# A change to a kernel

A Trainium2 kernel in raw Bass. Each change is traced through the code before it is run; then its result is given, and at the end why.

## The inputs

From the reference program:

~~~python
D_MODEL = 1024
BATCH = 1
SEQ = 256
DEPTH = 1
D_MIX = D_MODEL
ATT_HEADS = 8
ATT_HEAD_DIM = 64
ATT_WIDTH = ATT_HEADS * ATT_HEAD_DIM
DILATED_PATTERNS = ((128, 1), (512, 4), (2048, 16))
Q_BLOCK = 128
ROPE_THETA = 10000.0
GLA_HEADS = 4
GLA_KEY_DIM = 64
GLA_VAL_DIM = 128
GLA_KEY_WIDTH = GLA_HEADS * GLA_KEY_DIM
GLA_VAL_WIDTH = GLA_HEADS * GLA_VAL_DIM
GLA_GATE_RANK = 16
GLA_GATE_NORMALIZER = 16.0
GLA_CHUNK = 64
IN_SPLITS = (ATT_WIDTH, ATT_WIDTH, ATT_WIDTH, GLA_KEY_WIDTH, GLA_KEY_WIDTH,
             GLA_VAL_WIDTH, GLA_VAL_WIDTH, GLA_GATE_RANK)
D_IN = sum(IN_SPLITS)
N_EXPERTS = 32
TOP_K = 4
D_FF = D_MODEL
SWIGLU_LIMIT = 7.0
SWIGLU_ALPHA = 1.702
MOE_BLOCK = 128
NORM_EPS = 1e-6
N_MOD = 6
DN_HEADS = 4
DN_HEAD_DIM = 128
DN_WIDTH = DN_HEADS * DN_HEAD_DIM
DN_CONV = 4
DN_CHUNK = 64
MB_HEADS = 8
MB_HEAD_DIM = 64
MB_WIDTH = MB_HEADS * MB_HEAD_DIM
MB_BLOCK = 256
MB_TOPK = 3
MB_QCHUNK = 32
N_BRANCH = 2
DEPTH_3 = 2
CHUNK = 64
HGRN_BLOCK = 16
A_DK = 128
def setup_inputs(seed=0):
    out = dict(first_inputs(seed))
    for name, value in second_inputs(seed + 1).items():
        if name != "x":
            out[name + "_2"] = value
    for name, value in third_inputs(seed + 2).items():
        if name != "x":
            out[name + "_3"] = value
    return out
def setup_inputs(seed=0):
    import zlib
    import numpy as np
    out = dict(_drawn_inputs(seed))
    spreads = {}
    factors = {'b_gate': 2.745,
     'router_b': 2.98,
     'b_gate_up': 7.382,
     'b_down': 8.0,
     'g_post_ffn': 3.481,
     'g_pre_2': 5.869,
     'g_post_2': 8.0,
     'dn_norm_g_2': 8.0,
     'norm_mix_g_3': 6.987,
     'norm_ffn_g_3': 7.462,
     'hgrn_norm_g_3': 8.0,
     'odd_conv_b_3': 200.0,
     'odd_norm_g_3': 200.0,
     'ffn_conv_b_3': 8.0,
     'final_g_3': 21.263,
     'odd_conv_w_3': 3.844}
    for name, (base, spread) in spreads.items():
        noise = np.random.default_rng([zlib.crc32(name.encode()), seed]).standard_normal(out[name].shape)
        drawn = base * np.exp(spread * noise) if base else spread * noise
        out[name] = jnp.asarray(drawn.astype(out[name].dtype))
    for name, factor in factors.items():
        out[name] = (out[name] * factor).astype(out[name].dtype)
    return out
~~~

## The kernel

This version passes the check below. Parts that the changes do not touch are left out, as marked.

~~~python
from contextlib import ExitStack
import numpy as np
import concourse.bass as bass
from concourse import mybir
ALU = mybir.AluOpType
ACT = mybir.ActivationFunctionType
F32 = mybir.dt.float32
U32 = mybir.dt.uint32
I32 = mybir.dt.int32
AX = mybir.AxisListType
ADD, SUB, MUL, MAX, MIN = ALU.add, ALU.subtract, ALU.mult, ALU.max, ALU.min
D = 1024
# ... lines 13 to 20 left out
    same = (p // 64) == (f // 64)
# ... lines 22 to 52 left out
    at, cols, n = {}, [], 0
    for name, v in c.items():
        v = np.ascontiguousarray(v, dtype=np.float32)
        at[name] = (n, n + v.shape[1])
        n += v.shape[1]
        cols.append(v)
    return at, np.concatenate(cols, axis=1)
# ... lines 60 to 86 left out
class Tally:
    def __init__(self, sem, at):
        self.sem, self.at, self.n = sem, at, 0
    def __call__(self, *key):
        self.n += 1
        if key:
            self.at.made[key] = (self.sem, self.n)
        return self.sem, 1
    @property
    def now(self):
        return self.sem, self.n
    def name(self, *key):
        self.at.made[key] = (self.sem, self.n)
    def leave(self, *key):
        left = self.at.gone.setdefault(key, [])
        if (self.sem, self.n) not in left:
            left.append((self.sem, self.n))
class Banks:
    def __init__(self, ps, at, lo=0, hi=8):
        self.ps, self.at, self.lo, self.n, self.k = ps, at, lo, hi - lo, 0
        self.user, self.held = [()] * (hi - lo), set()
    def take(self, e, *key, hold=False):
        while self.k % self.n in self.held:
            self.k += 1
        i = self.k % self.n
        self.k += 1
        due = {}
        for user in self.user[i]:
            for sem, n in self.at.leavers(*user):
                due[sem.name] = max(due.get(sem.name, (0, sem)), (n, sem), key=lambda d: d[0])
        for n, sem in due.values():
            e.wait_ge(sem, n)
        self.user[i] = (("bank",) + key,)
        self.at.made[("bank", self.at.variant) + key] = self.lo + i
        if hold:
            self.held.add(i)
        return self.ps[:, self.lo + i, :]
# ... lines 124 to 127 left out
class Ring:
    def __init__(self, slots, sems, at, n):
        self.slots, self.sems, self.at, self.k, self.turn = slots, sems, at, 0, list(range(n))
        self.user, self.uses = [None] * len(slots), [0] * len(slots)
# ... lines 132 to 136 left out
    def fetch(self, e, src, n, *key, first=None):
        i = self.turn[self.k % len(self.turn)]
        self.k += 1
        if self.user[i] is not None:
            for sem, v in self.at.leavers(*self.user[i]):
                e.wait_ge(sem, v)
        elif i >= 4:
            e.wait_ge(*first[i])
        self.user[i] = ("w",) + key
# ... lines 146 to 156 left out
class Dry:
# ... lines 158 to 162 left out
    sem_inc = value_load = If = Else = op
# ... lines 164 to 173 left out
def cols(i):
    return slice(i * 128, i * 128 + 128)
# ... lines 176 to 180 left out
def memory(nc, ctx):
    n = [0]
    def sb(name, shape, dt=F32, c=ctx):
        n[0] += 1
        return c.enter_context(nc.sbuf_tensor(f"{name}_{n[0]}", shape, dt))
# ... lines 186 to 193 left out
    m.X = sb("X", [128, 2, D])
    m.MOD = sb("MOD", [128, 14, 8])
    m.GR = sb("GR", [128, 5, D])
    m.AUX = sb("AUX", [128, 4 * D])
    m.AC2 = m.AUX[:, 0:2 * D].rearrange("p (a n) -> p a n", a=4)
    m.GB, m.ROW = m.AUX[:, 2 * D:3 * D], m.AUX[0:1, 3 * D:4 * D]
# ... lines 200 to 203 left out
    with ExitStack() as ph:
        f = m.first = Mem()
        f.XN, f.HT = sb("XN", [128, 2, D], c=ph), sb("HT", [128, 8, 256], c=ph)
# ... lines 207 to 214 left out
        f.O = sb("O", [128, 2, D], c=ph)
        with ExitStack() as pa:
            f.att_s = sb("att_s", [128, 8, 384], c=pa)
            f.att_p = sb("att_p", [128, 4, 256], c=pa)
            f.att_m = sb("att_m", [128, 4, 8], c=pa)
        f.keT = sb("keT", [128, 2, 256], c=ph)
        f.AT = sb("AT", [128, 8, 128], c=ph)
        f.S = sb("S", [128, 4, 2, 128], c=ph)
    with ExitStack() as ph:
        f = m.moe = Mem()
        f.XN, f.HT = sb("XN2", [128, 2, D], c=ph), sb("HT2", [128, 8, 256], c=ph)
# ... lines 226 to 234 stand in the diff
        f.A1 = sb("A1", [128, D], c=ph)
        f.BD = f.AT[0:32, :, :].rearrange("p k n -> p (k n)")
        m.SLOTS.append(sb("w7", [128, 4096], c=ph)[:, :])
    with ExitStack() as ph:
        f = m.second = Mem()
        f.XN, f.HT = sb("XN3", [128, 2, D], c=ph), sb("HT3", [128, 8, 256], c=ph)
        f.O, f.zd = sb("O3", [128, 2, D], c=ph), sb("zd", [128, 2, 512], c=ph)
        f.CO, f.BG, f.AD = sb("CO", [128, 12, 256], c=ph), sb("BG", [128, 2, 8], c=ph), sb("AD", [128, 8], c=ph)
        f.zm, f.GC = sb("zm", [128, 2, 512], c=ph), sb("GC", [128, 2, 4, 4], c=ph)
        with ExitStack() as pm:
# ... lines 245 to 258 left out
    with ExitStack() as ph:
        f = m.even = Mem()
        f.XN, f.HT = sb("XE3", [128, 2, D], c=ph), sb("HE3", [128, 8, 256], c=ph)
# ... lines 262 to 285 left out
def build(nc, T, out):
    at_c, _ = const_table()
    with ExitStack() as ctx:
        m = memory(nc, ctx)
        ps = ctx.enter_context(nc.psum_tensor("ps", [128, 8, 512], F32))
# ... lines 291 to 303 left out
def programs(T, out, m, ps, sems, slots, at_c, at):
    pe, act, dve, pool = (Tally(sems[x], at) for x in (
        "psum_ready", "scalar_written", "vector_written", "gpsimd_written"))
    bank = Banks(ps, at)
    ring = Ring(m.SLOTS, slots, at, 4)
    X, MOD, GR, AC2, st, CT, VT, CS, EPSC = m.X, m.MOD, m.GR, m.AC2, m.st, m.CT, m.VT, m.CS, m.EPSC
    def C(name, a=0, b=None):
        lo, hi = at_c[name]
        return CT[:, lo + a:(hi if b is None else lo + b)]
    def V(name, j=0, k=1):
        return VT[:, VAT[name] + j:VAT[name] + j + k]
    ident, ones = C("ident"), C("ones")
# ... lines 316 to 321 left out
    def own(e, tally):
        if tally.n:
            e.wait_ge(*tally.now)
    def end(tally, who, stage):
        tally.name("end", stage, who)
    def join(e, stage):
        for who in ENGINES:
            sem, n = at("end", stage, who)
            if n:
                e.wait_ge(sem, n)
# ... lines 332 to 356 left out
    def start_act(e):
# ... lines 358 to 363 left out
        for i, (dst, src, cleared) in enumerate(vector_pieces(0)):
            if i == N_PIECES[0] // 2:
                e.wait_ge(*at("c turned"))
# ... lines 367 to 377 left out
        for i in range(0, NV, 4):
            n = min(4, NV - i)
            e.wait_ge(*at("vectors turned", i))
# ... lines 381 to 387 left out
        e.wait_ge(*at("ada rows", 3))
        spread_act(e, 8, CSB)
        inputs_landed(e)
    def spread_act(e, ccol, dst):
        e.wait_ge(*at("spread cleared"))
        e.activation(dst[:, :, 0:1], CS[:, ccol:ccol + 8].unsqueeze(2), ACT.Copy).then_inc(*act("spread", ccol))
    def first_put_act(e, k):
        e.wait_ge(*at("first", "f", k))
        for j in range(k, k + 2):
            e.activation(m.first.HT[:, j, :], half(j, "first", "f"), ACT.Identity, bias=MOD[:, 0, j:j + 1],
                         scale=MOD[:, 1, j:j + 1]).then_inc(*act())
# ... lines 399 to 405 left out
    def start_pe(e):
        e.wait_ge(sems["first_consts_landed"], 64)
        b = bank.take(e, "c")
        e.transpose(b[:, 0:24], VC, ident[0:24, 0:24]).then_inc(*pe("c turned"))
# ... lines 410 to 416 left out
        for i in range(0, NV, 4):
# ... lines 418 to 420 left out
            ins.then_inc(*pe("vectors turned", i))
# ... lines 422 to 432 left out
    def start_dve(e):
# ... lines 434 to 441 left out
        for i in range(2):
            e.tensor_scalar(m.first.XN[:, i, :], X[:, i, :], st[:, i:i + 1], None, MUL).then_inc(*dve("first", "xn"))
# ... lines 444 to 485 left out
        kind, _, _, _, j, (bias, gain, _), r = ADA[n]
# ... lines 487 to 494 left out
    ROW_BEFORE, ROWS_LANDED, before, landed = {}, {}, None, 0
# ... lines 496 to 509 left out
    def ada_acc_dve(e, n, ks=range(8), lo=0):
# ... lines 511 to 519 left out
        for k in ks:
            acc = AC2[:, 2 * i + k % 2, lo:]
# ... lines 522 to 538 left out
    def ada_sum_pe(e, n):
# ... lines 540 to 547 left out
        elif kind == "moe":
            rows = slice(64 * (j % 2), 64 * (j % 2) + 64)
# ... lines 550 to 576 left out
    def ada_put_dve(e, n):
# ... lines 578 to 580 left out
        if kind == "cols":
            bias, g, slot = rest
# ... lines 583 to 598 left out
        if kind == "moe":
            rows = slice(64 * (j % 2), 64 * (j % 2) + 64)
# ... lines 601 to 717 left out
    def out_pe(e, tag, parts, OT, step=None, between=None):
        for hf in range(2):
            bs = [bank.take(e, tag, hf, t, hold=True) for t in range(2)]
# ... lines 721 to 741 left out
    def squares_act(e, base, t, hf, src, scratch, *to):
# ... lines 743 to 748 left out
        else:
            own(e, act)
            e.activation(st[:, base + 8 + t:base + 9 + t], st[:, base + 2 + t:base + 3 + t], ACT.Sqrt,
                         bias=st[:, base + 4 + t:base + 5 + t], scale=1.0 / D).then_inc(*act(*to))
    def x_squares_act(e, f, tag, t):
        for hf in range(2):
# ... lines 755 to 760 left out
        for hf in range(2):
# ... lines 762 to 767 left out
        for hf in range(2):
# ... lines 769 to 773 left out
    def norm_put_act(e, f, tag, slot, t, hf):
        e.wait_ge(*at(tag, "n", t, hf))
        e.wait_ge(*at(tag, "mod"))
        for k in range(4 * hf, 4 * hf + 4):
            e.activation(f.HT[:, k, cols(t)], bank(tag, "n", t, hf)[:, cols(k - 4 * hf)], ACT.Identity,
                         bias=MOD[:, 2 * slot, k:k + 1], scale=MOD[:, 2 * slot + 1, k:k + 1]).then_inc(*act())
# ... lines 780 to 797 left out
    def gated_norm_dve(e, o, row, f, tag, slot, between=()):
        for hf, t in ((0, 0), (0, 1), (1, 0)):
# ... lines 800 to 824 left out
        for hf in range(2):
# ... lines 826 to 828 left out
    def post_norm_dve(e, o, row, f, tag, slot, between=(), last=None, parts=((0, 0), (0, 1), (1, 0))):
        for hf, t in parts:
# ... lines 831 to 835 left out
        for hf in ((1,) if len(parts) == 3 else (0, 1)):
# ... lines 837 to 849 left out
        for hf, t in parts:
            post_part_act(e, o, scratch, hf, t)
        x_squares_act(e, f, tag, 0)
        for hf in ((1,) if len(parts) == 3 else (0, 1)):
# ... lines 854 to 857 left out
    def attention_pe(e, tag, f, qT, kT, v, PT, piece):
        s = 0
        for t in range(2):
            nk, c0 = 128 * (t + 1), 0 if t == 0 else 128
            for g in range(2):
                bs = [bank.take(e, tag, "s", t, g, par) for par in range(2)]
# ... lines 864 to 905 left out
    def attention_dve(e, tag, f, mask, PT, O, step=None):
        for t in range(2):
            nk, c0 = 128 * (t + 1), 0 if t == 0 else 128
            mx = f.att_m
# ... lines 910 to 939 left out
        e.activation(r, r, ACT.Sqrt, bias=EPSC[:, :], scale=1.0 / 128).then_inc(*act(tag, "root"))
# ... lines 941 to 1009 left out
        ins = tok_pe(e, bank("out1", hf, t), w, hf * 512, 512, F1.HT, t, 4 * part, part == 0, part == 1)
# ... lines 1011 to 1037 left out
    def first_pe(e):
# ... lines 1039 to 1077 left out
        for t in range(2):
            bs = [bank.take(e, "gla", t, par) for par in range(2)]
# ... lines 1080 to 1087 left out
        for n in range(3):
            t, c0 = n // 2, 64 * (n % 2)
            bs = [bank.take(e, "glu", n, par) for par in range(2)]
# ... lines 1091 to 1098 left out
        for t in range(2):
            bs = [bank.take(e, "glo", t, par) for par in range(2)]
# ... lines 1101 to 1142 left out
    def first_act(e):
        bb, la, qd, ki, ke = (flat3(x) for x in (F1.bb, F1.la, F1.qd, F1.ki, F1.ke))
        last = F1.bb[:, :, :].rearrange("p a (n c) -> p (a n) c", c=64)[:, :, 63]
# ... lines 1146 to 1150 left out
        e.activation(bb, bb, ACT.Ln, bias=1.0).then_inc(*act("softplus1"))
# ... lines 1152 to 1197 left out
    def first_dve(e):
# ... lines 1199 to 1214 left out
        for j in range(2):
            e.tensor_tensor_scan(F1.bb[:, j, :], C("R64"), F1.la[:, j, :], 0.0, MUL, ADD).then_inc(*dve("bb"))
# ... lines 1217 to 1252 left out
        e.memset(F1.AT[:, :, :], 0.0).then_inc(*dve())
# ... lines 1254 to 1272 left out
        for t in range(2):
            G = F1.XN[:, t, 0:512]
# ... lines 1275 to 1299 left out
    FM = m.moe
# ... lines 1301 to 1305 left out
    wide = {"pe": Tally(sems["psum_ready_wide"], at), "act": Tally(sems["scalar_written_wide"], at),
            "dve": Tally(sems["vector_written_wide"], at), "pool": None}
    n_bias = [0]
    gu_bank, bank2 = Banks(ps, at, 0, 4), Banks(ps, at, 4, 8)
    def members(x):
        return (2 * x[1], 2 * x[1] + 1) if x[0] == "pair" else (x[1],)
    def side(x):
        return x[1] % 2 if x[0] == "pair" else 0
    def before(x, n=1):
# ... lines 1315 to 1326 left out
                    ring.fetch(e, gu_tile(ex_, h, kh), 4, "gu", ex_, h, kh, x[0], first=first)
        for d in range(2):
            for ex_ in members(x):
                ring.fetch(e, down_tile(ex_, d), 2, "down", ex_, d, x[0], first=first)
    def bias_act(e, x):
        after(e, before(x), "bias")
        for j, ex_ in enumerate(members(x)):
            e.dma_start(FM.BR[32 * j:32 * j + 1, :], T["b_gate_up"][0:1, ex_, :]).then_inc(sems["bias_rows_landed"], 16)
            n_bias[0] += 16
        at.made[(x, "rows")] = (sems["bias_rows_landed"], n_bias[0])
    def bias_pool(e, x):
        after(e, before(x), "act", 3)
        e.wait_ge(*at(x, "rows"))
        for j in reversed(range(len(members(x)))):
            n = 128 if j == len(members(x)) - 1 else 64
            own(e, pool)
            e.partition_broadcast(FM.BB[0:n, :], FM.BR[32 * j:32 * j + 1, :], n).then_inc(*pool(x, "bias"))
    def gather_dve(e, x):
        es, PG = members(x), FM.PG
        own(e, dve)
        own(e, wide["dve"])
        if x[0] == "pair":
            shape = [128, 2, 2, 64]
            v = [PG[:, s, :, :].rearrange("p t (e s) -> p t e s", e=2) for s in range(2)]
            io = iota[:, 0:64].unsqueeze(1).unsqueeze(1).broadcast_to(shape)
            e.tensor_tensor(v[0], io, FM.rk[:, :, es[0]:es[0] + 2].unsqueeze(3).broadcast_to(shape), ALU.is_equal).then_inc(*dve())
            own(e, dve)
            e.tensor_tensor(v[1], v[0], FM.G[:, :, es[0]:es[0] + 2].unsqueeze(3).broadcast_to(shape), MUL).then_inc(*dve(x, "pg"))
            return
        for t in range(2):
            e.tensor_scalar(PG[:, 0, t, :], iota, 128.0, FM.rk[:, t, es[0]:es[0] + 1], ADD, ALU.is_equal).then_inc(*dve())
            own(e, dve)
            e.tensor_scalar(PG[:, 1, t, :], PG[:, 0, t, :], FM.G[:, t, es[0]:es[0] + 1], None, MUL).then_inc(*dve(x, "pg"))
    def gather_pe(e, x):
        e.wait_ge(*at(x, "pg"))
        for k in range(0, 8, 4):
# ... lines 1363 to 1367 left out
            ins.then_inc(*pe(x, "xe", k))
# ... lines 1369 to 1371 left out
        ins.then_inc(*pe(x, "pg turned"))
    def gather_act(e, x):
        i, old = side(x), before(x, 2 if x[0] == "pair" else 1)
        after(e, old, "gu", 3)
        for k in range(0, 8, 4):
            e.wait_ge(*at(x, "xe", k))
            for j in range(4):
                e.activation(FM.XE[:, i, k + j, :], bank(x, "xe", k)[:, cols(j)], ACT.Identity, bias=MOD[:, 2, k + j:k + j + 1],
                             scale=MOD[:, 3, k + j:k + j + 1]).then_inc(*act(x, "xe out"))
            act.leave("bank", x, "xe", k)
        after(e, old, "scattered")
        e.wait_ge(*at(x, "pg turned"))
        e.activation(FM.PGT[:, i, :], bank(x, "pgt")[:, 0:256], ACT.Copy).then_inc(*act(x, "pgt"))
        act.leave("bank", x, "pgt")
    def gate_up_pe(e, x, h, kh):
        es = members(x)
        n = 128 // len(es)
        if kh == 0:
            if h == 0:
                e.wait_ge(*at(x, "xe out"))
            for q in (2 * h, 2 * h + 1):
                gu_bank.take(e, x, "gu", q)
        for ex_ in es:
            e.wait_ge(*at("w", "gu", ex_, h, kh, x[0]))
        for q in (2 * h, 2 * h + 1):
            b = bank(x, "gu", q)
            for k in range(4):
                for j, ex_ in enumerate(es):
                    ins = e.matmul(b[j * n:j * n + n, :], FM.XE[:, side(x), 4 * kh + k, j * n:j * n + n],
                                   ring.tile(512, 1024, "gu", ex_, h, kh, x[0])[:, k, 512 * (q % 2):512 * (q % 2) + 512],
                                   start=kh == 0 and k == 0, stop=kh == 1 and k == 3, skip_group_check=True)
            if kh == 1:
                ins.then_inc(*pe(x, "gu", q))
            elif q % 2:
                ins.then_inc(*pe())
        for ex_ in es:
            pe.leave("w", "gu", ex_, h, kh, x[0])
    def clamped_dve(e, u, tally, x, key, to, bank_key):
        v = FM.T1[:, :].rearrange("p (n a) -> p n a", a=2)
        e.tensor_scalar(v[:, :, 0], u[:, :, 0], 7.0, None, MIN).then_inc(*tally(x, "min", *key))
        e.tensor_scalar(v[:, :, 1], u[:, :, 1], 7.0, -7.0, MIN, MAX).then_inc(*tally())
        if bank_key:
            tally.leave("bank", *bank_key)
        own(e, tally)
# ... lines 1416 to 1423 stand in the diff
        e.wait_ge(*at(x, "gu", q))
        if q == 0:
            e.wait_ge(*at(x, "bias"))
        e.tensor_tensor(FM.T1[:, :], bank(x, "gu", q), FM.BB[:, q * 512:q * 512 + 512], ADD).then_inc(*dve())
        dve.leave("bank", x, "gu", q)
        own(e, dve)
        if q == 0:
            after(e, before(x), "turned", 1)
        clamped_dve(e, FM.T1[:, :].rearrange("p (n a) -> p n a", a=2), dve, x, (q,), A_[:, q * 256:q * 256 + 256], None)
    def gate_up_act(e, x, *key):
        e.wait_ge(*at(x, "min", *key))
        v = FM.T1[:, :].rearrange("p (n a) -> p n a", a=2)
        e.activation(FM.T2[:, :], v[:, :, 0], ACT.Sigmoid, scale=1.702).then_inc(*(wide["act"] if len(key) > 1 else act)(x, "sig", *key))
    def expert_turn_pe(e, x, d):
        e.wait_ge(*at(x, "act", 2 * d + 1))
        b = bank2.take(e, x, "turned", d)
        for j in range(4):
            ins = e.transpose(b[:, cols(j)], A_[:, cols(4 * d + j)], ident)
        ins.then_inc(*pe(x, "turned", d))
    def expert_turn_act(e, x, d):
        if d == 0:
            after(e, before(x), "down", 1)
        e.wait_ge(*at(x, "turned", d))
        e.activation(FM.AT[:, 4 * d:4 * d + 4, :].rearrange("p k n -> p (k n)"), bank(x, "turned", d), ACT.Copy).then_inc(
            *act(x, "at", d))
        act.leave("bank", x, "turned", d)
    def down_pe(e, x, d, ks):
        es = members(x)
        n = 128 // len(es)
        if ks[0] == 0:
# ... lines 1454 to 1457 left out
            for ex_ in es:
                e.wait_ge(*at("w", "down", ex_, d, x[0]))
        for hf in range(2):
            b = bank(x, "down", hf)
            for k in ks:
                for j, ex_ in enumerate(es):
                    ins = e.matmul(b[j * n:j * n + n, :], FM.AT[:, 4 * d + k, j * n:j * n + n],
                                   ring.tile(512, 1024, "down", ex_, d, x[0])[:, k, 512 * hf:512 * hf + 512],
                                   start=d == 0 and k == 0, stop=d == 1 and k == 3, skip_group_check=True)
            if ks[-1] == 3 and d == 1:
                ins.then_inc(*pe(x, "down", hf))
                bank2.drop(x, "down", hf)
            elif ks[-1] == 3 and hf == 1:
                ins.then_inc(*pe())
        if ks[-1] == 3:
            for ex_ in es:
                pe.leave("w", "down", ex_, d, x[0])
    def down_act(e, x):
        after(e, before(x), "scattered")
        for hf in range(2):
            e.wait_ge(*at(x, "down", hf))
            e.activation(Y_[:, hf * 512:hf * 512 + 512], bank(x, "down", hf), ACT.Copy).then_inc(*act(x, "y"))
            act.leave("bank", x, "down", hf)
    def scatter_pe(e, x):
        e.wait_ge(*at(x, "y"))
        e.wait_ge(*at(x, "pgt"))
        for t in range(2):
            for hf in range(2):
                b = gu_bank.take(e, x, "sc", t, hf)
                e.matmul(b, FM.PGT[:, side(x), cols(t)], Y_[:, hf * 512:hf * 512 + 512], start=True, stop=True,
                         skip_group_check=True).then_inc(*pe(x, "sc", t, hf))
        pe.name(x, "scattered")
    def scatter_dve(e, x, *key):
        tally = wide["dve"] if key else dve
        own(e, dve)
        own(e, wide["dve"])
        for t in range(2):
            for hf in range(2):
                o = FM.ACCM[:, t, hf * 512:hf * 512 + 512]
# ... lines 1497 to 1627 stand in the diff
        else:
            down_bias_pe(e)
        if p + 1 < len(PAIRS):
            gather_pe(e, PAIRS[p + 1])
    def pair_act(e, x):
        p = x[1]
        over = overs(e, x)
        more(e, x, over, "act", more_gather_act)
        gate_up_act(e, x, 0)
        gate_up_act(e, x, 1)
        more(e, x, over, "act", gate_up_more_act, 0)
        if p + 1 < len(PAIRS):
            gather_act(e, PAIRS[p + 1])
        expert_turn_act(e, x, 0)
        gate_up_act(e, x, 2)
        gate_up_act(e, x, 3)
        more(e, x, over, "act", gate_up_more_act, 1)
        expert_turn_act(e, x, 1)
        down_act(e, x)
        more(e, x, over, "act", more_down_act)
    def gate_up_more_act(e, x, j, h):
# ... lines 1649 to 1657 stand in the diff
        gate_up_dve(e, x, 1)
        more(e, x, over, "dve", more_gate_up_dve, 0)
        before_dve(e, p)
# ... lines 1661 to 1667 stand in the diff
        else:
            down_bias_dve(e)
    def down_bias_pe(e):
        e.wait_ge(*at("GT", "out"))
        for t in range(2):
            for hf in range(2):
                b = bank2.take(e, "BD", t, hf)
                e.matmul(b, FM.GT[:, cols(t)], FM.BD[:, hf * 512:hf * 512 + 512], start=True, stop=True,
                         skip_group_check=True).then_inc(*pe("BD", t, hf))
    def down_bias_dve(e):
        for t in range(2):
            for hf in range(2):
                e.wait_ge(*at("BD", t, hf))
                e.tensor_copy(FM.ACCM[:, t, hf * 512:hf * 512 + 512], bank("BD", t, hf)).then_inc(*dve())
# ... lines 1682 to 1715 left out
    def rest(e, body, tally, who):
        e.wait_ge(*at("flags"))
        flag = e.value_load(FM.flag[0:1, 32:33], min_val=0, max_val=1)
        taken = e.If(flag == 1)
        taken.__enter__()
        if tally is None:
# ... lines 1722 to 1724 left out
            with e.Else():
                for s, a, z in zip(slots, uses, ring.uses):
                    if z > a:
                        e.wait_ge(s, 16 * a)
                        e.sem_inc(s, 16 * (z - a))
# ... lines 1730 to 1736 left out
        with e.Else():
            e.wait_ge(tally.sem, n)
            e.sem_inc(tally.sem, tally.n - n)
            if who == "act":
                e.wait_ge(sems["bias_rows_landed"], rows_)
                e.sem_inc(sems["bias_rows_landed"], n_bias[0] - rows_)
# ... lines 1743 to 1749 left out
    def router_load_pool(e):
        e.wait_ge(*at("att1", "s", 1, 1))
        e.dma_start(FM.RW[:, :, :], T["router_w"][0].rearrange("(p k) e -> p k e", k=8)).then_inc(sems["router_landed"], 16)
        e.dma_start(FM.RB[:, :], T["router_b"].broadcast_to([128, 32])).then_inc(sems["router_landed"], 16)
# ... lines 1754 to 1756 left out
    def moe_pool(e):
        e.wait_ge(*at(PAIRS[0], "pg"))
# ... lines 1759 to 1763 left out
    def moe_pe(e):
# ... lines 1765 to 1779 left out
        e.matmul(b[:, 64:96], ones, FM.sl[:, 1, :], start=False, stop=True, skip_group_check=True).then_inc(*pe("ranks"))
# ... lines 1781 to 1784 left out
        ins.then_inc(*pe("GT"))
        gu_bank.user, bank2.user = bank.user[0:4], bank.user[4:8]
        gather_pe(e, PAIRS[0])
        e.wait_ge(*at("flags"))
# ... lines 1789 to 1793 left out
        bank.user = list(gu_bank.user) + list(bank2.user)
        norm_pe(e, m.second, "second")
        end(pe, "pe", "moe")
    def moe_act(e):
        for t in range(2):
            e.wait_ge(*at("chosen", t))
            e.activation(FM.w4[:, 3, :], FM.lg[:, t, :], ACT.Exp, bias=FM.c4[:, t, 1:2]).then_inc(*act("weights", t))
            e.wait_ge(*at("weighed", t))
        bias_act(e, PAIRS[0])
        e.wait_ge(*at("GT"))
        e.activation(FM.GT[:, :], bank("GT")[0:32, 0:256], ACT.Copy).then_inc(*act("GT", "out"))
        act.leave("bank", "GT")
        gather_act(e, PAIRS[0])
        e.wait_ge(*at("flags"))
# ... lines 1808 to 1824 left out
    def moe_dve(e):
        lg, G, rk, sl, m8, w4, c4 = FM.lg, FM.G, FM.rk, FM.sl, FM.m8, FM.w4, FM.c4
# ... lines 1827 to 1829 left out
        for t in range(2):
# ... lines 1831 to 1837 left out
            e.tensor_scalar(gt, lg[:, t, :], m8[:, t, 3:4], None, ALU.is_gt).then_inc(*dve())
            e.tensor_scalar(eq, lg[:, t, :], m8[:, t, 3:4], None, ALU.is_equal).then_inc(*dve())
            own(e, dve)
            e.tensor_reduce(c4[:, t, 0:1], gt, AX.X, ADD).then_inc(*dve())
            e.tensor_tensor_scan(cs, C("ones", 0, 32), eq, 0.0, MUL, ADD).then_inc(*dve())
# ... lines 1843 to 1849 left out
        for t in range(2):
            e.wait_ge(*at("weights", t))
            own(e, dve)
            e.tensor_tensor_reduce(G[:, t, :], x, sl[:, t, :], 1.0, 0.0, MUL, ADD, c4[:, t, 2:3]).then_inc(*dve("weighed", t))
            own(e, dve)
            e.reciprocal(c4[:, t, 3:4], c4[:, t, 2:3]).then_inc(*dve())
            own(e, dve)
            e.tensor_scalar(G[:, t, :], G[:, t, :], c4[:, t, 3:4], None, MUL).then_inc(*dve("gates"))
        e.wait_ge(*at("ranks"))
        b = bank("ranks")
        for t in range(2):
            own(e, dve)
            e.scalar_tensor_tensor(out=rk[:, t, :], in0=b[:, 32 * t:32 * t + 32], scalar=1.0, in1=sl[:, t, :], op0=ADD,
                                   op1=MUL).then_inc(*dve())
            own(e, dve)
            e.tensor_scalar(rk[:, t, :], rk[:, t, :], -1.0, None, ADD).then_inc(*dve())
# ... lines 1866 to 1877 stand in the diff
            pair_dve(e, x)
        scatter_dve(e, PAIRS[-1])
        end(dve, "dve", "pairs")
        rest(e, rest_dve, dve, "dve")
        for t in range(2):
            e.tensor_tensor(FM.XN[:, t, :], FM.ACCM[:, t, :], GR[:, 0, :], MUL).then_inc(*dve())
        own(e, dve)
        post_x_dve(e, "experts", FM, "second", 0)
        post_x_dve(e, "experts", FM, "second", 1)
        scale_dve(e, m.second, "second", 0)
# ... lines 1888 to 1893 left out
    SG = [GR[:, g:g + 2, :].rearrange("p b (j t) -> p b j t", j=4) for g in (0, 3)]
# ... lines 1895 to 1901 left out
    def out_sync(e, tag, src, parts, n):
        for hf in range(2):
            for s, (rows, k0) in enumerate(parts):
                if n is not None:
                    ada_load(e, n + hf)
                ring.load(e, src[k0 * 128:k0 * 128 + rows, hf * 512:hf * 512 + 512], rows, 512, tag, hf, s)
    def tables_again(e):
        for sem, v in at.leavers(*ring.user[6]):
            e.wait_ge(sem, v)
# ... lines 1911 to 1919 left out
        for hf in range(2):
# ... lines 1921 to 1928 left out
    def second_pool(e):
        e.dma_start(F2.AD[:, 0:4], T["a_log_2"].broadcast_to([128, 4])).then_inc(sems["decay_landed"], 16)
        e.dma_start(F2.AD[:, 4:8], T["dt_bias_2"].broadcast_to([128, 4])).then_inc(sems["decay_landed"], 16)
# ... lines 1932 to 1969 left out
    def proj_piece_dve(e, i, j):
        e.wait_ge(*at("proj piece", i, j))
        to = SG[i // 2][:, 1, j, :]
        e.tensor_tensor(to, bank("proj piece", i, j)[:, 0:256], to, MUL).then_inc(*dve())
        dve.leave("bank", "proj piece", i, j)
    def unit_pe(e, g):
        e.wait_ge(*at("unit", g, "square"))
        for i in range(2):
            b = bank.take(e, "unit", g, i)
            e.matmul(b, ones, SQ2[:, 512 * i:512 * i + 512], start=True, stop=True, skip_group_check=True).then_inc(
                *pe("unit", g, i))
    def unit_act(e, g):
        e.wait_ge(*at("unit", g, 1))
        for i in range(2):
            e.activation(SQ2[:, 512 * i:512 * i + 512], bank("unit", g, i), ACT.Ln, bias=EPSC[:, :]).then_inc(*act())
# ... lines 1985 to 1998 left out
    def inverse_pe(e, t, s):
        p, tok = F2.per[t], cols(t)
        W = (W5[t], W6[t])
        if s == 0:
# ... lines 2003 to 2005 left out
            e.matmul(b2, ones, W6[t], start=True, stop=True, skip_group_check=True).then_inc(*pe("dr", t))
# ... lines 2007 to 2069 left out
    def inverse_dve(e, t, s):
        p, tok = F2.per[t], cols(t)
        W = (W5[t], W6[t])
        def left(i):
# ... lines 2074 to 2076 left out
            e.tensor_tensor(heads(W[i % 2], 4), heads(p.aT[:, :], 4), bc(C(f"H{2 << i}"), 4), MUL).then_inc(*dve("left", t, i))
        if s == 0:
            e.tensor_tensor(heads(W5[t], 4), bc(C("U64"), 4), ex(F2.BG[:, t, 4:8], 128), MUL).then_inc(*dve())
            e.tensor_tensor(heads(W6[t], 4), bc(ident, 4), ex(F2.BG[:, t, 0:4], 128), MUL).then_inc(*dve("d in", t))
# ... lines 2081 to 2272 left out
        e.activation(sp, sp, ACT.Ln, bias=1.0).then_inc(*act())
# ... lines 2274 to 2353 left out
    def second_dve(e):
# ... lines 2355 to 2432 left out
        for hf in range(2):
# ... lines 2434 to 2442 left out
            mx = F2.MX[:, 4 * hf:4 * hf + 4, :]
            own(e, dve)
            e.tensor_tensor(mx, mx, SG[hf][:, 1, :, :], ADD).then_inc(*dve("mx"))
# ... lines 2446 to 2578 left out
        e.activation(bcu, bcu, ACT.Ln, bias=1.0).then_inc(*act("e softplus"))
# ... lines 2580 to 2604 left out
        e.activation(lk, lk, ACT.Ln, bias=1.0).then_inc(*act("z softplus"))
# ... lines 2606 to 2665 left out
            e.tensor_tensor(LK[:, :, c0:c0 + 128], LK[:, :, c0:c0 + 128], bc(C("SU"), 4), MUL).then_inc(*dve("LK"))
# ... lines 2667 to 2753 left out
        for hf in range(2):
            ring.load(e, wio[:, 1024 + 512 * hf:1536 + 512 * hf], 1024, 512, "ov", hf)
        for hf in range(2):
# ... lines 2757 to 2765 left out
        hf, t = s // 2, s % 2
# ... lines 2767 to 2771 left out
        ins = tok_pe(e, bank("og", hf, t), w[:, ks[0]:ks[-1] + 1, :], 0, 512, FO.HT, t, ks[0], ks[0] == 0, ks[-1] == 7)
# ... lines 2773 to 2786 left out
        hf, t = s // 2, s % 2
# ... lines 2788 to 2812 left out
        for hf in range(2):
# ... lines 2814 to 2858 left out
        e.activation(BS, BS, ACT.Ln, bias=1.0).then_inc(*act("o softplus"))
# ... lines 2860 to 2870 left out
        for hf in range(2):
# ... lines 2872 to 2995 left out
        for hf in range(2):
# ... lines 2997 to 3081 left out
    for name, shape in shapes.items():
# ... lines 3083 to 3097 left out
~~~

## The check

Each version is built for the chip and then run in the instruction-level simulator with its race detector on. The run must end, and the outputs must be finite and agree with the reference within bounds. A version can fail by a data race, a semaphore race, a deadlock, NaN or inf, wrong values, a read of memory that it has not written, or a refusal by the build. The simulator fills memory that was never written with NaN and refuses most reads of bytes that still belong to an earlier tile.

## Change 1, to the kernel above

~~~diff
--- before.py
+++ after.py
@@ -226,9 +226,9 @@
         f.RW, f.RB = sb("RW", [128, 8, 32], c=ph), sb("RB", [128, 32], c=ph)
         f.lg, f.G, f.rk, f.sl = (sb(x, [128, 2, 32], c=ph) for x in ("lg", "G", "rk", "sl"))
         f.m8, f.w4, f.c4 = sb("m8", [128, 2, 8], c=ph), sb("w4", [128, 4, 32], c=ph), sb("c4", [128, 2, 4], c=ph)
-        f.flag, f.mxc = sb("flag", [128, 33], I32, c=ph), sb("mxc", [128, 34], c=ph)
-        f.ACCM, f.GT = sb("ACCM", [128, 2, D], c=ph), sb("GT", [32, 256], c=ph)
-        f.PG, f.PGT = sb("PG", [128, 2, 2, 128], c=ph), sb("PGT", [128, 4, 256], c=ph)
+        f.flag, f.mxc = sb("flag", [128, 65], I32, c=ph), sb("mxc", [128, 66], c=ph)
+        f.ACCM, f.GT = sb("ACCM", [128, 2, D], c=ph), f.RW[0:32, :, :].rearrange("p k n -> p (k n)")
+        f.PG, f.PGT = sb("PG", [128, 2, 2, 128], c=ph), sb("PGT", [128, 6, 256], c=ph)
         f.XE = sb("XE", [128, 3, 8, 128], c=ph)
         f.BR, f.BB = sb("BR", [33, 2048], c=ph), sb("BB", [128, 2048], c=ph)
         f.T1, f.T2, f.AT = sb("T1", [128, 512], c=ph), sb("T2", [128, 256], c=ph), sb("AT2", [128, 8, 128], c=ph)
@@ -1416,8 +1416,9 @@
         e.scalar_tensor_tensor(out=v[:, :, 1], in0=v[:, :, 1], scalar=1.0, in1=v[:, :, 0], op0=ADD, op1=MUL).then_inc(*tally())
         e.wait_ge(*at(x, "sig", *key))
         own(e, tally)
-        e.tensor_tensor(to.rearrange("s (j p) -> s p j", j=2), v[:, :, 1].rearrange("s (p j) -> s p j", j=2),
-                        FM.T2[:, :].rearrange("s (p j) -> s p j", j=2), MUL).then_inc(*tally(x, "act", *key))
+        j = 1 if bank_key else 2
+        e.tensor_tensor(to.rearrange("s (j p) -> s p j", j=j), v[:, :, 1].rearrange("s (p j) -> s p j", j=j),
+                        FM.T2[:, :].rearrange("s (p j) -> s p j", j=j), MUL).then_inc(*tally(x, "act", *key))
     def gate_up_dve(e, x, q):
         own(e, dve)
         own(e, wide["dve"])
@@ -1497,131 +1498,172 @@
                 e.wait_ge(*at(x, "sc", *key, t, hf))
                 e.tensor_tensor(o, o, bank(x, "sc", *key, t, hf), ADD).then_inc(*tally(x, "acc"))
                 tally.leave("bank", x, "sc", *key, t, hf)
-    def XM(j):
-        return FM.XE[:, 2, :, 64 * j:64 * j + 64]
+    def XM(j, s=None):
+        lo = 64 * j + (32 * s if s else 0)
+        return FM.XE[:, 2, :, lo:lo + (64 if s is None else 32)]
     def AM(j):
         return FM.A1[:, 512 * j:512 * j + 512]
+    def strip(g):
+        return slice(32 * g, 32 * g + 32)
     def more_gather_dve(e, x, j):
         own(e, dve)
-        own(e, wide["dve"])
-        shape, ex_, one = [128, 2, 2, 64], members(x)[j], FM.PG[:, 0, :, 0:64]
+        shape, ex_, one = [128, 2, 4, 32], members(x)[j], FM.PG[:, 0, :, 0:64]
         e.tensor_tensor(one, bc(iota[:, 64:128], 2), FM.rk[:, :, ex_:ex_ + 1].broadcast_to([128, 2, 64]), ALU.is_equal).then_inc(
-            *wide["dve"]())
-        own(e, wide["dve"])
-        e.tensor_tensor(FM.PG[:, 1, :, :].rearrange("p t (e s) -> p t e s", e=2), one.unsqueeze(2).broadcast_to(shape),
-                        FM.G[:, :, ex_:ex_ + 1].unsqueeze(3).broadcast_to(shape), MUL).then_inc(*wide["dve"](x, "pg", j))
+            *dve())
+        own(e, dve)
+        for s in range(2):
+            e.tensor_tensor(weighted(s).rearrange("p t (g s) -> p t g s", g=4), one[:, :, strip(s)].unsqueeze(2).broadcast_to(shape),
+                            FM.G[:, :, ex_:ex_ + 1].unsqueeze(3).broadcast_to(shape), MUL).then_inc(*dve(x, "pg", j))
         e.wait_ge(*at(x, "pg turned", j))
+    def weighted(s):
+        return FM.T1[:, 0:256].rearrange("p (t n) -> p t n", t=2) if s else FM.PG[:, 1, :, :]
     def more_gather_pe(e, x, j):
         e.wait_ge(*at(x, "pg", j))
-        b = bank2.take(e, x, "xe", j, 0)
+        b = bank2.take(e, x, "xs", j)
         for k in range(8):
             for t in range(2):
                 ins = e.matmul(b[:, 64 * k:64 * k + 64], FM.XN[:, t, cols(k)], FM.PG[:, 0, t, 0:64], start=t == 0, stop=t == 1,
                                skip_group_check=True)
-        ins.then_inc(*wide["pe"](x, "xe", j, 0))
+        ins.then_inc(*wide["pe"](x, "xs", j))
         b = bank2.take(e, x, "pgt", j)
-        for t in range(2):
-            ins = e.transpose(b[:, cols(t)], FM.PG[:, 1, t, :], ident)
+        for s in range(2):
+            for t in range(2):
+                ins = e.transpose(b[:, 256 * s + 128 * t:256 * s + 128 * t + 128], weighted(s)[:, t, :], ident)
         ins.then_inc(*wide["pe"](x, "pg turned", j))
     def more_gather_act(e, x, j):
-        e.wait_ge(*at(x, "xe", j, 0))
+        e.wait_ge(*at(x, "xs", j))
         for k in range(8):
-            e.activation(XM(j)[:, k, :], bank(x, "xe", j, 0)[:, 64 * k:64 * k + 64], ACT.Identity, bias=MOD[:, 2, k:k + 1],
+            e.activation(XM(j)[:, k, :], bank(x, "xs", j)[:, 64 * k:64 * k + 64], ACT.Identity, bias=MOD[:, 2, k:k + 1],
                          scale=MOD[:, 3, k:k + 1]).then_inc(*wide["act"](x, "xe out", j))
-        wide["act"].leave("bank", x, "xe", j, 0)
+        wide["act"].leave("bank", x, "xs", j)
         e.wait_ge(*at(x, "pg turned", j))
-        e.activation(FM.PGT[:, 2 + j, :], bank(x, "pgt", j)[:, 0:256], ACT.Copy).then_inc(*wide["act"](x, "pgt", j))
+        e.activation(FM.PGT[:, 2 + 2 * j:4 + 2 * j, :].rearrange("p s t -> p (s t)"), bank(x, "pgt", j), ACT.Copy).then_inc(
+            *wide["act"](x, "pgt", j))
         wide["act"].leave("bank", x, "pgt", j)
-    def more_gate_up_pe(e, x, j, h):
+    def every_other(row, g):
+        return row.rearrange("p (q n j a) -> p q j n a", q=2, j=2, a=2)[:, g // 2, g % 2]
+    def more_gate_up_pe(e, x, j, s, h):
         ex_, row = members(x)[j], slice(32 * j, 32 * j + 1)
-        b = bank2.take(e, x, "gu", h, j)
-        if h == 0:
-            e.wait_ge(*at(x, "xe out", j))
-            e.wait_ge(*at(x, "rows"))
-        for g in range(2):
-            e.matmul(b[64 * g:64 * g + 64, :], ones[row, 0:64], FM.BR[row, 1024 * h + 512 * g:1024 * h + 512 * g + 512], start=True,
-                     stop=False, skip_group_check=True)
+        if s == 0:
+            bank2.take(e, x, "gu", h, j)
+            if h == 0:
+                e.wait_ge(*at(x, "xe out", j))
+                e.wait_ge(*at(x, "rows"))
+        b = bank(x, "gu", h, j)[:, 256 * s:256 * s + 256].rearrange("p (n a) -> p n a", a=2)
+        for g in range(4):
+            e.matmul(b[strip(g)], ones[row, 0:32], every_other(FM.BR[row, 1024 * h:1024 * h + 1024], g), start=True, stop=False,
+                     skip_group_check=True)
         for kh in range(2):
             w = ring.tile(512, 1024, "gu", ex_, h, kh, x[0])
             for k in range(4):
-                for g in range(2):
-                    ins = e.matmul(b[64 * g:64 * g + 64, :], XM(j)[:, 4 * kh + k, :], w[:, k, 512 * g:512 * g + 512], start=False,
+                for g in range(4):
+                    ins = e.matmul(b[strip(g)], XM(j, s)[:, 4 * kh + k, :], every_other(w[:, k, :], g), start=False,
                                    stop=kh == 1 and k == 3, skip_group_check=True)
-        ins.then_inc(*wide["pe"](x, "gu", h, j))
-        for kh in range(2):
-            wide["pe"].leave("w", "gu", ex_, h, kh, x[0])
+        ins.then_inc(*wide["pe"](x, "gu", h, j, s))
+        if s:
+            for kh in range(2):
+                wide["pe"].leave("w", "gu", ex_, h, kh, x[0])
     def more_gate_up_dve(e, x, j, h):
         own(e, dve)
         own(e, wide["dve"])
-        e.wait_ge(*at(x, "gu", h, j))
+        e.wait_ge(*at(x, "gu", h, j, 1))
         clamped_dve(e, bank(x, "gu", h, j).rearrange("p (n a) -> p n a", a=2), wide["dve"], x, (h, j),
                     AM(j)[:, 256 * h:256 * h + 256], (x, "gu", h, j))
-    def more_down_pe(e, x, j):
+    def more_down_pe(e, x, j, s):
         ex_ = members(x)[j]
-        e.wait_ge(*at(x, "act", 1, j))
-        b = bank2.take(e, x, "turned", "more", j)
-        for i in range(4):
-            ins = e.transpose(b[:, cols(i)], AM(j)[:, cols(i)], ident)
-        ins.then_inc(*wide["pe"](x, "turned", "more", j))
-        b = bank2.take(e, x, "down", "more", j)
-        e.wait_ge(*at(x, "at", "more", j))
+        if s == 0:
+            e.wait_ge(*at(x, "act", 1, j))
+            bank2.take(e, x, "turned", "more", j)
+        b = bank(x, "turned", "more", j)
+        for h in range(2):
+            ins = e.transpose(b[:, 256 * s + 128 * h:256 * s + 128 * h + 128],
+                              AM(j)[:, 256 * h + 128 * s:256 * h + 128 * s + 128], ident)
+        ins.then_inc(*wide["pe"](x, "turned", "more", j, s))
+        if s == 0:
+            bank2.take(e, x, "down", "more", j)
+        b = bank(x, "down", "more", j)[:, 256 * s:256 * s + 256]
+        e.wait_ge(*at(x, "at", "more", j, s))
         for d in range(2):
             w = ring.tile(512, 1024, "down", ex_, d, x[0])
             for k in range(4):
+                for g in range(4):
+                    ins = e.matmul(b[strip(g)], XM(j, s)[:, 4 * d + k, :], w[:, k, 256 * g:256 * g + 256],
+                                   start=d == 0 and k == 0, stop=d == 1 and k == 3, skip_group_check=True)
+        ins.then_inc(*wide["pe"](x, "down", "more", j, s))
+        if s:
+            for d in range(2):
+                wide["pe"].leave("w", "down", ex_, d, x[0])
+        e.wait_ge(*at(x, "y", j, s))
+        for t in range(2):
+            for hf in range(2):
+                b = bank2.take(e, x, "sc", j, s, t, hf)
                 for g in range(2):
-                    ins = e.matmul(b[64 * g:64 * g + 64, :], FM.XE[:, 2, 4 * d + 2 * j + k % 2, 64 * (k // 2):64 * (k // 2) + 64],
-                                   w[:, k, 512 * g:512 * g + 512], start=d == 0 and k == 0, stop=d == 1 and k == 3,
-                                   skip_group_check=True)
-        ins.then_inc(*wide["pe"](x, "down", "more", j))
-        for d in range(2):
-            wide["pe"].leave("w", "down", ex_, d, x[0])
-        e.wait_ge(*at(x, "y", j))
-        for t in range(2):
-            for hf in range(2):
-                b, rows = bank2.take(e, x, "sc", j, t, hf), slice(64 * hf, 64 * hf + 64)
-                e.matmul(b, FM.PGT[rows, 2 + j, cols(t)], AM(j)[rows, :], start=True, stop=True,
-                         skip_group_check=True).then_inc(*wide["pe"](x, "sc", j, t, hf))
+                    rows = strip(2 * hf + g)
+                    ins = e.matmul(b[:, 256 * g:256 * g + 256], FM.PGT[rows, 2 + 2 * j + s, cols(t)],
+                                   AM(j)[rows, 256 * s:256 * s + 256], start=True, stop=True, skip_group_check=True)
+                ins.then_inc(*wide["pe"](x, "sc", j, s, t, hf))
     def more_down_act(e, x, j):
-        e.wait_ge(*at(x, "turned", "more", j))
-        v = FM.XE[:, 2, :, :].rearrange("p (d i) n -> p d i n", d=2)[:, :, 2 * j:2 * j + 2, :]
-        e.activation(v, bank(x, "turned", "more", j).rearrange("p (d i n) -> p d i n", d=2, i=2), ACT.Copy).then_inc(
-            *wide["act"](x, "at", "more", j))
-        wide["act"].leave("bank", x, "turned", "more", j)
-        e.wait_ge(*at(x, "down", "more", j))
-        e.activation(AM(j), bank(x, "down", "more", j), ACT.Copy).then_inc(*wide["act"](x, "y", j))
-        wide["act"].leave("bank", x, "down", "more", j)
+        for s in range(2):
+            e.wait_ge(*at(x, "turned", "more", j, s))
+            e.activation(XM(j, s), bank(x, "turned", "more", j)[:, 256 * s:256 * s + 256].rearrange("p (k n) -> p k n", k=8),
+                         ACT.Copy).then_inc(*wide["act"](x, "at", "more", j, s))
+            wide["act"].leave("bank", x, "turned", "more", j)
+            e.wait_ge(*at(x, "down", "more", j, s))
+            e.activation(AM(j)[:, 256 * s:256 * s + 256], bank(x, "down", "more", j)[:, 256 * s:256 * s + 256], ACT.Copy).then_inc(
+                *wide["act"](x, "y", j, s))
+            wide["act"].leave("bank", x, "down", "more", j)
+    def passed(e, tally, n):
+        if n:
+            e.wait_ge(tally.sem, n)
+        e.sem_inc(tally.sem, tally.n - n)
+    def both_users(users):
+        for b, user in zip((gu_bank, bank2), users):
+            b.user = [u + tuple(v for v in w if v not in u) for u, w in zip(user, b.user)]
     def more(e, x, over, who, part, *args):
-        extra = wide[who]
         for j in range(2):
-            n, users = extra.n, [list(b.user) for b in (gu_bank, bank2)]
+            n, users = wide[who].n, [list(b.user) for b in (gu_bank, bank2)]
             with e.If(over[j] == 1):
                 part(e, x, j, *args)
             with e.Else():
-                if n:
-                    e.wait_ge(extra.sem, n)
-                e.sem_inc(extra.sem, extra.n - n)
+                passed(e, wide[who], n)
             if who == "pe":
-                for b, user in zip((gu_bank, bank2), users):
-                    b.user = [u + tuple(v for v in w if v not in u) for u, w in zip(user, b.user)]
-    def overs(e, x):
-        return [e.value_load(FM.flag[0:1, ex_:ex_ + 1], min_val=0, max_val=1) for ex_ in members(x)]
+                both_users(users)
+    def strips(e, x, over, who, part, *args):
+        for j in range(2):
+            n, users = wide[who].n, [list(b.user) for b in (gu_bank, bank2)]
+            with e.If(over[j] == 1):
+                part(e, x, j, 0, *args)
+                n1, users1 = wide[who].n, [list(b.user) for b in (gu_bank, bank2)]
+                with e.If(over[2 + j] == 1):
+                    part(e, x, j, 1, *args)
+                with e.Else():
+                    passed(e, wide[who], n1)
+                if who == "pe":
+                    both_users(users1)
+            with e.Else():
+                passed(e, wide[who], n)
+            if who == "pe":
+                both_users(users)
+    def overs(e, x, n=1):
+        return [e.value_load(FM.flag[0:1, 33 * i + ex_:33 * i + ex_ + 1], min_val=0, max_val=1) for i in range(n)
+                for ex_ in members(x)]
     def pair_pe(e, x):
         p = x[1]
-        over = overs(e, x)
+        over = overs(e, x, 2)
         gate_up_pe(e, x, 0, 0)
         more(e, x, over, "pe", more_gather_pe)
         gate_up_pe(e, x, 0, 1)
-        more(e, x, over, "pe", more_gate_up_pe, 0)
+        strips(e, x, over, "pe", more_gate_up_pe, 0)
         between_pe(e, p)
         gate_up_pe(e, x, 1, 0)
         expert_turn_pe(e, x, 0)
         gate_up_pe(e, x, 1, 1)
-        more(e, x, over, "pe", more_gate_up_pe, 1)
+        strips(e, x, over, "pe", more_gate_up_pe, 1)
         down_pe(e, x, 0, range(3))
         expert_turn_pe(e, x, 1)
         down_pe(e, x, 0, range(3, 4))
         down_pe(e, x, 1, range(4))
-        more(e, x, over, "pe", more_down_pe)
+        strips(e, x, over, "pe", more_down_pe)
     def between_pe(e, p):
         if p:
             scatter_pe(e, PAIRS[p - 1])
@@ -1649,9 +1691,11 @@
         gate_up_act(e, x, h, j)
     def pair_dve(e, x):
         p = x[1]
-        over = overs(e, x)
+        over = overs(e, x, 2)
         e.wait_ge(*at(x, "pg turned"))
-        more(e, x, over, "dve", more_gather_dve)
+        own(e, wide["dve"])
+        for j in range(2):
+            more_gather_dve(e, x, j)
         if p + 1 < len(PAIRS):
             gather_dve(e, PAIRS[p + 1])
         gate_up_dve(e, x, 0)
@@ -1661,7 +1705,7 @@
         gate_up_dve(e, x, 2)
         gate_up_dve(e, x, 3)
         more(e, x, over, "dve", more_gate_up_dve, 1)
-        more(e, x, over, "dve", scatter_dve)
+        strips(e, x, over, "dve", scatter_dve)
     def before_dve(e, p):
         if p:
             scatter_dve(e, PAIRS[p - 1])
@@ -1866,12 +1910,13 @@
         gather_dve(e, PAIRS[0])
         mx = FM.mxc
         e.tensor_scalar(mx[:, 0:32], b[:, 64:96], 64.5, None, ALU.is_gt).then_inc(*dve())
-        e.tensor_reduce(mx[:, 33:34], b[:, 64:96], AX.X, MAX).then_inc(*dve())
+        e.tensor_scalar(mx[:, 33:65], b[:, 64:96], 96.5, None, ALU.is_gt).then_inc(*dve())
+        e.tensor_reduce(mx[:, 65:66], b[:, 64:96], AX.X, MAX).then_inc(*dve())
         dve.leave("bank", "ranks")
         own(e, dve)
-        e.tensor_scalar(mx[:, 32:33], mx[:, 33:34], 128.5, None, ALU.is_gt).then_inc(*dve())
-        own(e, dve)
-        e.tensor_copy(FM.flag[:, :], mx[:, 0:33]).then_inc(*dve("flags"))
+        e.tensor_scalar(mx[:, 32:33], mx[:, 65:66], 128.5, None, ALU.is_gt).then_inc(*dve())
+        own(e, dve)
+        e.tensor_copy(FM.flag[:, :], mx[:, 0:65]).then_inc(*dve("flags"))
         ada_put_dve(e, 15)
         e.wait_ge(*at("flags"))
         for x in PAIRS:
~~~

### Trace

1. Hunks in order.
 - Memory: `flag` grows to 65 columns, `mxc` to 66, and `PGT` to 6 slots. `GT` becomes a view of `RW[0:32]`.
 - `clamped_dve`: the final rearrangement uses j=1 for the overflow path and j=2 otherwise.
 - Overflow functions: 64 extra slots become two sets s of 32. Strips of 32 partitions are used. The banks keyed "xs", "pgt", "gu", "turned", "down" and "sc" are in `bank2`; `T1` holds the second weighted one-hot.
 - New control: `passed`, `both_users`, nested `strips`, and `overs` with n=2.
 - `pair_dve`: `more_gather_dve` runs unconditionally on the main `dve` tally.
 - Flags: a second threshold of 96.5 goes in columns 33..64, and the maximum moves to column 65.

2. Does the `GT` alias destroy `RW` early? `RW` has 8*32 = 256 columns, so the view is [32,256], the old shape. ACT writes it after `at("GT")`, which PE signals with its transposes, later in `moe_pe` than the rank sums. The router matmuls that read `RW` are in left-out lines. The rank sums depend on the choice made from the logits, so that reading is over. No fault appears here.

3. Flags. `33 * i + ex_` gives ex_ for i=0 and 33+ex_ for i=1. `mx[:, 33:65]` holds the 96.5 tests and column 32 the 128.5 test. `mx[:, 0:65]` is copied to all 65 integers after `own(e, dve)`. For a pair, over = [64 of e0, 64 of e1, 96 of e0, 96 of e1], so `over[2 + j]` is right.

4. Gather. The compare with `iota[:, 64:128]` writes [128,2,64], `own(e, dve)` follows, then s=0 writes `PG[:,1]` and s=1 writes `T1[:,0:256]`, each as [128,2,4,32]. Is `T1` still in use? The previous pair's readers were awaited through "sig"; both tallies are owned. `e.wait_ge(*at(x, "pg turned", j))` protects the reuse for j=1 and for `gather_dve`. If the flag is 0, `passed` on PE raises that semaphore to the same value, so the wait ends.

5. Gate and up. `every_other` with q=2, n=128, j=2, a=2 picks columns 512q+4n+2j+a; g=0 starts at 0, g=1 at 2, g=3 at 514. The result [32,128,2] fits `b[strip(g)]`. Hidden index 256q+2n+j agrees with chunk 4h+g of the down weights, since the normal path splits each 256 into (p j). The start flag of s=1 clears bits in a bank whose s=0 groups are finished, which costs no data. With s=1 skipped, DVE reads old bank contents, still ordered by the take; harmless rows are never scattered.

6. Activations. DVE reads the whole bank, so `AM(j)[:, 256h:256h+256]` holds s=0 in 256h..+127 and s=1 in 256h+128..+255. The transposes read `256 * h + 128 * s`, consistent. But `more_down_act` at s=0 writes y to `AM(j)[:, 256 * s:256 * s + 256]`, columns 0..255. Is column 128..255 dead by then? It is h=0, s=1, which PE transposes only in its s=1 part, after waiting for `at(x, "y", j, 0)`. The input of that transpose is therefore replaced with y. For an expert with more than 96 rows this gives finite wrong values, in a defined order.

7. Bank use of `more_down_pe`. `bank2 = Banks(ps, at, 4, 8)` has four banks. The "down" holds of the normal path are dropped in `down_pe` before this code. Let "turned" get bank i. Then "down" gets i+1, sc(0,0) gets i+2, sc(0,1) gets i+3, sc(1,0) gets i again, and sc(1,1) gets i+1, modulo 4. All six takes happen in part s=0.

8. What does sc(1,0) wait for? `take` loops over `self.at.leavers(*user)` and keeps the maximum n per semaphore. The user of bank i is ("bank", x, "turned", "more", j). `more_down_act` now calls `wide["act"].leave("bank", x, "turned", "more", j)` inside `for s in range(2)`, and `leave` appends each distinct value. Run by hand from tally value a: s=0 copy a+1, leave a+1; s=0 y a+2; s=1 copy a+3, leave a+3; s=1 y a+4. The maximum is a+3. The body of `leavers` is left out; the names, the appended list and the maximum in `take` say it returns these entries.

9. Can ACT reach a+3 while PE waits there? ACT in s=1 first executes `e.wait_ge(*at(x, "turned", "more", j, 1))`. That wide PE value is raised by the s=1 transposes, or by `passed(e, wide[who], n1)` in the inner Else. Both stand after the whole s=0 part, so after sc(1,0). PE waits for ACT at a+3, ACT waits for PE's s=1 "turned" value. Neither advances. Both values of the second flag give the cycle, as soon as `over[j] == 1`.

10. Could DVE or the outer Else release it? The outer Else is the branch for flag 0 only. DVE raises its own tally and no PE semaphore. The fault of step 6 sits behind this stop, since PE never starts s=1.

11. The scatter matmuls before the stop: `rows = strip(2 * hf + g)` for g=0,1 uses row tiles 0 and 32 (or 64 and 96) into columns 0..255 and 256..511 of one bank. The Trainium skill's PSUM page says two TensorE writes from different row tiles of one tiling mode into one bank and quadrant collide. The gated-attention code takes a bank per `par`; this one does not. On silicon that is a hazard at sc(0,0). Whether the race detector tracks two writes of one PE queue this way is not shown by the lines.

12. Shapes elsewhere: `PGT` index 2+2j+s reaches 5 of 6; the "pgt" bank copies 512 columns into two slots; `XM(j, s)` is [128,8,32], as the copy expects. In `scatter_dve`, key (j,s) matches `at(x, "sc", j, s, t, hf)`. These hold.

13. Weighing. The cycle of step 9 is certain for any pair expert with more than 64 tokens, and 256 tokens times 4 choices over 32 experts with an enlarged router bias make one likely, though the counts are not printed. The row-tile collision comes a little earlier but its detection is uncertain; the overwritten activations come later. The run is expected to stop with PE and ACT waiting on each other, the collision in step 11 being the main alternative.

Verdict before the run: it deadlocks (chance of passing: 9 in 100).

### Result

The version failed with a data race.

~~~text
PsumBankConflict: PSUM bank conflict (core 0): PE WRITE(ps) and the earlier PE WRITE(ps) both use PSUM bank 4, partitions 0-31, and nothing orders them: the earlier instruction is PE instruction #766 and engine PE is only synchronized with PE instructions through #765. PSUM collision: two Tensor Engine matmuls from different row tiles (stationary operands at SBUF partitions 0 and 32, tiling mode 32x128) write the same PSUM bank quadrant (partitions 0-127 and 0-127) without ordering. The PE array runs different row tiles of one tiling mode concurrently; on trn2 this is NRT error 1004 (PSUM_COLLISION) at 4 or more fp32 columns per matmul and silently wrong sums at 1-2 columns.
Prior Instruction I-1427 :  PE Matmult wait:S[scalar_written]>=115 out=[dt.float32@ps_set+2048:[[4096, 128], [1, 256]]] in=[dt.float32@A1_62_set:[[1024, 32], [1, 256]], dt.float32@PGT_55_set+512:[[1536, 32], [1, 128]]] start_tensor_calc=True stop_tensor_calc=True tile_size=(32, 128) tile_position=(0, 0) 
Current Instruction I-1428 :  PE Matmult out=[dt.float32@ps_set+2304:[[4096, 128], [1, 256]]] in=[dt.float32@A1_62_set+32768:[[1024, 32], [1, 256]], dt.float32@PGT_55_set+49664:[[1536, 32], [1, 128]]] start_tensor_calc=True stop_tensor_calc=True tile_size=(32, 128) tile_position=(32, 0)  update:S[psum_ready_wide]++1
~~~

## Trying a fix

Step 11 found this: I-1427 at row tile (0, 0) and I-1428 at (32, 0) both write bank 4. The repair gives each strip its own bank, holding both token tiles. Steps 6 and 9 name faults behind it, so banks, ACT branches and `y` columns are split by `s`.

~~~diff
--- before.py
+++ after.py
@@ -1497,11 +1497,16 @@
                 o = FM.ACCM[:, t, hf * 512:hf * 512 + 512]
                 e.wait_ge(*at(x, "sc", *key, t, hf))
-                e.tensor_tensor(o, o, bank(x, "sc", *key, t, hf), ADD).then_inc(*tally(x, "acc"))
+                b = bank(x, "sc", *key, t, hf)
+                if key:
+                    c0 = 512 * t + 256 * hf
+                    o, b = FM.ACCM[:, :, c0:c0 + 256], b.rearrange("p (t n) -> p t n", t=2)
+                e.tensor_tensor(o, o, b, ADD).then_inc(*tally(x, "acc"))
                 tally.leave("bank", x, "sc", *key, t, hf)
     def XM(j, s=None):
         lo = 64 * j + (32 * s if s else 0)
         return FM.XE[:, 2, :, lo:lo + (64 if s is None else 32)]
-    def AM(j):
-        return FM.A1[:, 512 * j:512 * j + 512]
+    def AM(j, s=None):
+        a = FM.A1[:, 512 * j:512 * j + 512]
+        return a if s is None else a.rearrange("p (h s n) -> p s h n", h=2, s=2)[:, s]
     def strip(g):
         return slice(32 * g, 32 * g + 32)
@@ -1574,13 +1579,10 @@
         if s == 0:
             e.wait_ge(*at(x, "act", 1, j))
-            bank2.take(e, x, "turned", "more", j)
-        b = bank(x, "turned", "more", j)
+        b = bank2.take(e, x, "turned", "more", j, s)
         for h in range(2):
             ins = e.transpose(b[:, 256 * s + 128 * h:256 * s + 128 * h + 128],
                               AM(j)[:, 256 * h + 128 * s:256 * h + 128 * s + 128], ident)
         ins.then_inc(*wide["pe"](x, "turned", "more", j, s))
-        if s == 0:
-            bank2.take(e, x, "down", "more", j)
-        b = bank(x, "down", "more", j)[:, 256 * s:256 * s + 256]
+        b = bank2.take(e, x, "down", "more", j, s)[:, 256 * s:256 * s + 256]
         e.wait_ge(*at(x, "at", "more", j, s))
         for d in range(2):
@@ -1595,22 +1597,20 @@
                 wide["pe"].leave("w", "down", ex_, d, x[0])
         e.wait_ge(*at(x, "y", j, s))
-        for t in range(2):
-            for hf in range(2):
-                b = bank2.take(e, x, "sc", j, s, t, hf)
-                for g in range(2):
-                    rows = strip(2 * hf + g)
-                    ins = e.matmul(b[:, 256 * g:256 * g + 256], FM.PGT[rows, 2 + 2 * j + s, cols(t)],
-                                   AM(j)[rows, 256 * s:256 * s + 256], start=True, stop=True, skip_group_check=True)
-                ins.then_inc(*wide["pe"](x, "sc", j, s, t, hf))
-    def more_down_act(e, x, j):
-        for s in range(2):
-            e.wait_ge(*at(x, "turned", "more", j, s))
-            e.activation(XM(j, s), bank(x, "turned", "more", j)[:, 256 * s:256 * s + 256].rearrange("p (k n) -> p k n", k=8),
-                         ACT.Copy).then_inc(*wide["act"](x, "at", "more", j, s))
-            wide["act"].leave("bank", x, "turned", "more", j)
-            e.wait_ge(*at(x, "down", "more", j, s))
-            e.activation(AM(j)[:, 256 * s:256 * s + 256], bank(x, "down", "more", j)[:, 256 * s:256 * s + 256], ACT.Copy).then_inc(
-                *wide["act"](x, "y", j, s))
-            wide["act"].leave("bank", x, "down", "more", j)
+        for g in range(4):
+            b = bank2.take(e, x, "sc", j, s, g // 2, g % 2)
+            for t in range(2):
+                ins = e.matmul(b[:, 256 * t:256 * t + 256].rearrange("p (h n) -> p h n", h=2),
+                               FM.PGT[strip(g), 2 + 2 * j + s, cols(t)], AM(j, s)[strip(g)], start=True, stop=True,
+                               skip_group_check=True)
+            ins.then_inc(*wide["pe"](x, "sc", j, s, g // 2, g % 2))
+    def more_down_act(e, x, j, s):
+        e.wait_ge(*at(x, "turned", "more", j, s))
+        e.activation(XM(j, s), bank(x, "turned", "more", j, s)[:, 256 * s:256 * s + 256].rearrange("p (k n) -> p k n", k=8),
+                     ACT.Copy).then_inc(*wide["act"](x, "at", "more", j, s))
+        wide["act"].leave("bank", x, "turned", "more", j, s)
+        e.wait_ge(*at(x, "down", "more", j, s))
+        e.activation(AM(j, s), bank(x, "down", "more", j, s)[:, 256 * s:256 * s + 256].rearrange("p (h n) -> p h n", h=2),
+                     ACT.Copy).then_inc(*wide["act"](x, "y", j, s))
+        wide["act"].leave("bank", x, "down", "more", j, s)
     def passed(e, tally, n):
         if n:
@@ -1674,5 +1674,5 @@
     def pair_act(e, x):
         p = x[1]
-        over = overs(e, x)
+        over = overs(e, x, 2)
         more(e, x, over, "act", more_gather_act)
         gate_up_act(e, x, 0)
@@ -1687,5 +1687,5 @@
         expert_turn_act(e, x, 1)
         down_act(e, x)
-        more(e, x, over, "act", more_down_act)
+        strips(e, x, over, "act", more_down_act)
     def gate_up_more_act(e, x, j, h):
         gate_up_act(e, x, h, j)
~~~

Each scatter bank now receives one row tile, so queue order suffices. Part 0 waits only for its own turned and down reads, and `y` replaces only columns already transposed. ACT skips part 1 with PE, so it reads no untaken bank. Bank takes per expert rise from ten to twelve, and ACT gains two loaded flags and a nested branch. Those limits and left-out consumers are the remaining risk; a pass is likely. Chance of passing: 77 in 100.

The patched version passed the check.

The run confirms that the patched version passes; it was not run on a chip. The patch cures the collision; its hunks for steps 6 and 9 were not tested alone. Against "waits only for its own turned and down reads": the takes of "turned", "down" and the first two "sc" banks also wait for earlier users' reads. The s=1 "turned" take now waits for DVE's first s=0 add; change 1 took no bank there. The ten and twelve takes are those of `more_down_pe` alone, with both parts run; the gather and gate-up takes come on top.

## Why change 1 failed

The Trainium skill's PSUM page gives the rule: different row tiles of one tiling mode may not write one bank and quadrant at once, whatever the columns; TensorE issue order does not protect them.

Before change 1, rows 0-63 and 64-127 were also two row tiles, but `bank2.take(e, x, "sc", j, t, hf)` gave each its own bank. A chip would meet the fault: the page measured error 1004 at 4 or more columns, and here there are 256.

The trace in hindsight. The forecast was wrong. Step 11 reached the very pair, `rows = strip(2 * hf + g)` at sc(0,0), but left the checker's view open, and step 13, though it placed the collision earlier, rated the stop likelier. The check counts data races, and the PSUM page gives this collision its own rule, so the rule should have decided. Order decided too: sc(0,0) is issued before sc(1,0), where step 9 puts its stop, so the collision is met first on any schedule.

The cycle of steps 8 and 9 was not run, but is likely: `leave("bank", x, "turned", "more", j)` stands inside the s loop, though the body of `leavers` is left out. Step 6's fault holds; the s=1 transpose that would read the overwritten columns of `AM(j)` was not run either. The patched version has neither: "turned" and "down" are taken and left per s, ACT follows the inner branch through `strips`, and y goes to `AM(j, s)`, whose columns have already been transposed.

To carry over. When a matmul's stationary rows are cut into more strips, check that no two row tiles of one tiling mode write one PSUM bank and quadrant with nothing but queue order between them. Disjoint columns and one TensorE queue do not order different row tiles of one tiling mode.
